# A change to a kernel

A Trainium2 kernel in Tile. Each change is traced through the code before it is run; then its result is given, and at the end why.

## The inputs

From the reference program:

~~~python
D_MODEL = 1024
BATCH = 1
SEQ = 1024
DEPTH = 2
N_MIXERS = 2
N_A_LAYERS = (DEPTH + 1) // 2
N_B_LAYERS = DEPTH // 2
NORM_EPS = 1e-5
D_FF = 4 * D_MODEL
N_MOD = 6
S5_WIDTH = D_MODEL
S5_GROUP = 16
S5_GROUPS = S5_WIDTH // S5_GROUP
S5_STATE = 64
S5_CHUNK = 128
S5_DT_MIN = 0.001
S5_DT_MAX = 0.1
M2_D_INNER = 2 * D_MODEL
M2_HEADDIM = 64
M2_HEADS = M2_D_INNER // M2_HEADDIM
M2_GROUPS = 4
M2_HPG = M2_HEADS // M2_GROUPS
M2_STATE = 128
M2_CONV = 4
M2_CHUNK = 128
M2_CONV_DIM = M2_D_INNER + 2 * M2_GROUPS * M2_STATE
M2_IN_DIM = M2_D_INNER + M2_CONV_DIM + M2_HEADS
M2_DT_MIN = 0.001
M2_DT_MAX = 0.1
kernel_name = 'hybrid_s5_ssd_adaln_trunk'
~~~

The reference program's inputs, by name, type and shape:

~~~text
x: float32 [1, 1024, 1024]
c: float32 [1, 1024]
ada_w: float32 [2, 1024, 6144]
ada_b: float32 [2, 6144]
norm_mix_g: float32 [2, 1024]
norm_mlp_g: float32 [2, 1024]
mlp_w1: float32 [2, 1024, 4096]
mlp_w2: float32 [2, 4096, 1024]
s5_w_in: float32 [1, 1024, 1024]
s5_lambda_re: float32 [1, 64, 64]
s5_lambda_im: float32 [1, 64, 64]
s5_log_dt: float32 [1, 64]
s5_b_re: float32 [1, 64, 64, 16]
s5_b_im: float32 [1, 64, 64, 16]
s5_c_re: float32 [1, 64, 16, 64]
s5_c_im: float32 [1, 64, 16, 64]
s5_d: float32 [1, 1024]
s5_w_glu: float32 [1, 1024, 2048]
s5_b_glu: float32 [1, 2048]
m2_w_in: float32 [1, 1024, 5152]
m2_conv_w: float32 [1, 4, 3072]
m2_conv_b: float32 [1, 3072]
m2_dt_bias: float32 [1, 32]
m2_a_log: float32 [1, 32]
m2_d: float32 [1, 32]
m2_norm_g: float32 [1, 2048]
m2_w_out: float32 [1, 2048, 1024]
final_norm_g: float32 [1024]
~~~

## The kernel

This version passes the check below.

~~~python
import math
import struct
from contextlib import ExitStack
from types import SimpleNamespace
import concourse.bass as bass
import concourse.tile as tile
from concourse import mybir
from concourse.masks import make_identity
from concourse._compat import with_exitstack
F32 = mybir.dt.float32
F32R = mybir.dt.float32r
I32 = mybir.dt.int32
AF = mybir.ActivationFunctionType
ALU = mybir.AluOpType
PSUM = bass.MemoryType.PSUM
DRAM = bass.MemoryType.DRAM
P = 128
D = 1024
L = 1024
HT = 512
KT = D // P
EPS = 1e-5
MAGIC = 12582912.0
TWO_PI = 6.283185
C_ADAB = 0
C_GMIX = 96
C_GMLP = 112
C_GFIN = 128
C_BGLU = 136
C_CONVW = 152
C_CONVB = 248
C_D = 272
C_NG = 288
C_N = 304
def bits(v):
    return struct.unpack("I", struct.pack("f", v))[0]
def unbits(v):
    return struct.unpack("f", struct.pack("I", v))[0]
def half_of(half):
    return slice(half * HT, half * HT + HT)
def blk(i, n=P):
    return slice(i * n, i * n + n)
def psum(K):
    K.turn += 1
    if K.wide and K.turn % 7 >= 4:
        return K.pw.tile([P, 512], F32, tag="pw", name="pd")
    return K.ps.tile([P, 512], F32, tag="ps", name="pd")
def psw(K):
    return K.pw.tile([P, 512], F32, tag="pw", name="pm")
def tmp(K, name):
    return K.tmp.tile([P, 512], F32, tag="t", bufs=6, name=name)
def split(K, hi, lo, src):
    K.nc.scalar.copy(hi, src)
    K.nc.vector.tensor_tensor(lo, src, hi.bitcast(F32), op=ALU.subtract)
def unit(K, src):
    raw = K.raw.tile([P, 1024], F32, tag="raw", name="raw")
    K.nc.sync.dma_start(raw, src)
    hi = K.wt.tile([P, 1024], F32R, tag="whi", name="whi")
    lo = K.wt.tile([P, 1024], F32R, tag="wlo", name="wlo")
    split(K, hi, lo, raw)
    return hi, lo
def mm3(K, ps, terms):
    n = len(terms)
    for i, (wh, wl, xh, xl) in enumerate(terms):
        K.nc.tensor.matmul(ps, wh, xh, start=i == 0, stop=False)
        K.nc.tensor.matmul(ps, wh, xl, start=False, stop=False)
        K.nc.tensor.matmul(ps, wl, xh, start=False, stop=i == n - 1)
def project(K, u, h, half):
    p = psum(K)
    wh, wl = u
    mm3(K, p, [(wh[:, blk(k)], wl[:, blk(k)], *h[k][half]) for k in range(KT)])
    return p
def rsqrt(K, y, v):
    V = K.nc.vector
    n = v.shape[1]
    i = K.tmp.tile([P, n], I32, tag="rsi", name="rsi")
    t = K.tmp.tile([P, n], F32, tag="rst", name="rst")
    V.tensor_scalar(i, v.bitcast(I32), 1, None, op0=ALU.logical_shift_right)
    V.tensor_scalar(i, i, -1, 0x5F3759DF, op0=ALU.mult, op1=ALU.add)
    yy = i.bitcast(F32)
    for _ in range(3):
        V.scalar_tensor_tensor(t, yy, -0.5, yy, op0=ALU.mult, op1=ALU.mult)
        V.tensor_tensor(t, t, v, op=ALU.mult)
        V.scalar_tensor_tensor(y, t, 1.5, yy, op0=ALU.add, op1=ALU.mult)
        yy = y
def pss(K):
    return K.pss.tile([P, 512], F32, tag="pss", name="pn")
def spread(K, y, bank=pss):
    pb = bank(K)
    for j in range(4):
        K.nc.tensor.matmul(pb[:, blk(j)], y[:, j:j + 1].to_broadcast([P, P]), K.ident, start=True, stop=True)
    return pb
def rstd_half(K, xs, bank=pss):
    nc = K.nc
    ss = K.tmp.tile([P, 512], F32, tag="ss", bufs=1, name="ss")
    for k, xa in enumerate(xs):
        if k == 0:
            nc.scalar.activation(ss, xa, AF.Square)
        else:
            sq = tmp(K, "sq")
            nc.scalar.activation(sq, xa, AF.Square)
            nc.vector.tensor_tensor(ss, ss, sq, op=ALU.add)
    pt = pss(K)
    for j in range(4):
        nc.tensor.matmul(pt[:, j:j + 1], ss[:, blk(j)], K.ones, start=True, stop=True)
    v = K.tmp.tile([P, 4], F32, tag="rsv", name="rsv")
    nc.vector.tensor_scalar(v, pt[:, 0:4], 1.0 / D, EPS, op0=ALU.mult, op1=ALU.add)
    y = K.tmp.tile([P, 4], F32, tag="rsy", name="rsy")
    rsqrt(K, y, v)
    return spread(K, y, bank)
def rstd_first(K, x, load):
    nc = K.nc
    pr = [psw(K), psw(K)]
    for k in range(KT):
        load(k)
        for f in range(2):
            sq = tmp(K, "sq")
            nc.scalar.activation(sq, x[k][f], AF.Square)
            nc.tensor.matmul(pr[f][0:1], K.ones, sq, start=k == 0, stop=k == KT - 1)
    row = K.wt.tile([P, 1024], F32, tag="whi", name="row")
    for f in range(2):
        nc.scalar.copy(row[0:1, half_of(f)], pr[f][0:1])
    pt = pss(K)
    for j in range(8):
        nc.tensor.matmul(pt[:, j:j + 1], row[0:1, blk(j)], K.ones[0:1], start=True, stop=True)
    v = K.tmp.tile([P, 8], F32, tag="rfv", name="rfv")
    nc.vector.tensor_scalar(v, pt[:, 0:8], 1.0 / D, EPS, op0=ALU.mult, op1=ALU.add)
    y = K.tmp.tile([P, 8], F32, tag="rfy", name="rfy")
    rsqrt(K, y, v)
    return [spread(K, y[:, f * 4:f * 4 + 4], b) for f, b in ((0, psw), (1, pss))]
def norm_half(K, x, h, half, G, sh):
    pb = rstd_half(K, [x[k][half] for k in range(KT)])
    h_half(K, h, half)
    for k in range(KT):
        norm_tile(K, x[k][half], h[k][half], pb, G[:, k:k + 1], sh[:, k:k + 1])
def norm_tile(K, x, h, pb, G, sh):
    nc = K.nc
    t = tmp(K, "nt")
    hi, lo = h
    nc.vector.scalar_tensor_tensor(t, x, G, pb, op0=ALU.mult, op1=ALU.mult)
    nc.scalar.activation(hi, t, AF.Identity, bias=sh)
    nc.vector.scalar_tensor_tensor(lo, t, sh, hi.bitcast(F32), op0=ALU.add, op1=ALU.subtract)
def h_tile(K, k, half, s, dtype=F32R):
    nm = f"h{k}{half}{'hl'[s]}"
    return K.hp.tile([P, HT], dtype, tag=nm, name=nm)
def h_half(K, h, half):
    for k in range(KT):
        h[k][half] = (h_tile(K, k, half, 0), h_tile(K, k, half, 1))
def h_new():
    return [[None, None] for _ in range(KT)]
def x_tiles(pool, order=range(KT)):
    x = h_new()
    for k in order:
        for f in range(2):
            x[k][f] = pool.tile([P, HT], F32, tag=f"x{k}{f}", name=f"x{k}{f}")
    return x
def x_load(K, x, src):
    for k in range(KT):
        for f in range(2):
            K.nc.sync.dma_start(x[k][f], src[k, :, half_of(f)])
def together(main, other, ratio):
    for _ in main:
        for _ in range(ratio):
            next(other, None)
def drain(gen):
    for _ in gen:
        pass
def mod_setup(K, c):
    nc = K.nc
    t = K.raw.tile([P, 1024], F32, tag="raw", name="craw")
    nc.sync.dma_start(t, c.to_broadcast([P, D]))
    K.cond = K.const.tile([P, D], F32, name="cond")
    nc.scalar.activation(K.cond, t, AF.Tanh, scale=0.5)
    nc.vector.scalar_tensor_tensor(K.cond, K.cond, 1.0, t, op0=ALU.add, op1=ALU.mult)
    cc, tc = K.tmp.tile([P, 8], F32, tag="cc", name="cc"), K.tmp.tile([P, 8], F32, tag="ct", name="ct")
    nc.sync.dma_start(cc, K.io.ccol)
    nc.scalar.activation(tc, cc, AF.Tanh, scale=0.5)
    K.condc = K.const.tile([P, 8], F32, name="condc")
    nc.vector.scalar_tensor_tensor(K.condc, tc, 1.0, cc, op0=ALU.add, op1=ALU.mult)
    K.mod = K.const.tile([P, 96], F32, name="mod")
    K.G = K.const.tile([P, 32], F32, name="G")
def mod_block(K, ada, i, j):
    nc = K.nc
    o = i * 48 + j * 8
    acc = K.tmp.tile([P, 8], F32, tag="macc", name="macc")
    for k in range(8):
        mod_dot(K, ada[i, j * 8 + k], acc[:, k:k + 1])
        if k < 7:
            yield
    m = K.mod[:, o:o + 8]
    nc.vector.scalar_tensor_tensor(
        m, acc, 0.5, K.cst[:, C_ADAB + o:C_ADAB + o + 8], op0=ALU.mult, op1=ALU.add
    )
    if j in (1, 4):
        s = i * 2 + (j == 4)
        g0 = (C_GMLP if j == 4 else C_GMIX) + i * 8
        nc.vector.scalar_tensor_tensor(
            K.G[:, s * 8:s * 8 + 8], m, 1.0, K.cst[:, g0:g0 + 8], op0=ALU.add, op1=ALU.mult
        )
    yield
def mod_dot(K, w, acc):
    r = K.raw.tile([P, 1024], F32, tag="raw", name="ada")
    K.nc.sync.dma_start(r, w)
    K.nc.vector.scalar_tensor_tensor(r, r, 1.0, K.cond, op0=ALU.mult, op1=ALU.mult, accum_out=acc)
def mod_first(K, ada, k):
    V = K.nc.vector
    pm = psw(K)
    for j in range(2):
        r = K.raw.tile([P, 1024], F32, tag="raw", name="ada")
        K.nc.sync.dma_start(r, ada[j * 8 + k])
        for i in range(KT):
            K.nc.tensor.matmul(
                pm[:, j:j + 1], r[:, blk(i)], K.condc[:, i:i + 1], start=i == 0, stop=i == KT - 1
            )
    m = K.mod[:, k:16:8]
    V.scalar_tensor_tensor(m, pm[:, 0:2], 0.5, K.cst[:, C_ADAB + k:C_ADAB + 16:8], op0=ALU.mult, op1=ALU.add)
    V.scalar_tensor_tensor(
        K.G[:, k:k + 1], K.mod[:, 8 + k:9 + k], 1.0, K.cst[:, C_GMIX + k:C_GMIX + k + 1], op0=ALU.add, op1=ALU.mult
    )
def mod_gate(K, ada, k):
    V = K.nc.vector
    acc = K.tmp.tile([P, 1], F32, tag="mac1", name="mac1")
    mod_dot(K, ada[0, 16 + k], acc)
    m = K.mod[:, 16 + k:17 + k]
    V.scalar_tensor_tensor(m, acc, 0.5, K.cst[:, C_ADAB + 16 + k:C_ADAB + 17 + k], op0=ALU.mult, op1=ALU.add)
    V.tensor_scalar(K.g1h[:, k:k + 1], m, 0.5, None, op0=ALU.mult)
def mods(K, ada, i, js):
    for j in js:
        yield from mod_block(K, ada, i, j)
def modv(K, i, j):
    return K.mod[:, i * 48 + j * 8:i * 48 + j * 8 + 8]
def mlp(K, apool, x, h, w1, w2, g2, mid):
    nc = K.nc
    for fg in range(8):
        us = [unit(K, w1[fg * 4 + i]) for i in range(4)]
        a = {}
        for f in range(2):
            for i in range(4):
                p = project(K, us[i], h, f)
                r, sq = tmp(K, "r"), tmp(K, "sq")
                hi = apool.tile([P, HT], F32R, tag="ah", name="ah", bufs=8)
                lo = apool.tile([P, HT], F32R, tag="al", name="al", bufs=8)
                nc.scalar.activation(r, p, AF.Relu)
                nc.scalar.activation(hi, r, AF.Square)
                nc.vector.tensor_tensor(sq, r, r, op=ALU.mult)
                nc.vector.tensor_tensor(lo, sq, hi.bitcast(F32), op=ALU.subtract)
                a[f, i] = (hi, lo)
        yield
        us = [unit(K, w2[fg, i]) for i in range(4)]
        for f in range(2):
            for m in range(KT):
                accumulate(K, us, a, f, m, x, g2)
            if fg == 7:
                mid(f)
        yield
def accumulate(K, us, a, f, m, x, gate, to=None):
    p = psum(K)
    wh, wl = us[m // 2]
    o = (m % 2) * 4
    mm3(K, p, [(wh[:, blk(o + k)], wl[:, blk(o + k)], *a[f, k]) for k in range(4)])
    o = (to or x)[m][f]
    K.nc.vector.scalar_tensor_tensor(o, p, gate[:, m:m + 1], x[m][f], op0=ALU.mult, op1=ALU.add)
def exp_acc(K, pool, x, n, minus_one=False):
    V = K.nc.vector
    def T(nm, dt=F32):
        return pool.tile([P, n], dt, tag=f"ea_{nm}{n}", bufs=1, name=f"ea_{nm}")
    xc, k, r, p, ki = T("xc"), T("k"), T("r"), T("p"), T("ki", I32)
    e = T(f"e{int(minus_one)}")
    V.tensor_scalar(xc, x, -87.0, 88.0, op0=ALU.max, op1=ALU.min)
    V.tensor_scalar(k, xc, 1.4426950408889634, MAGIC, op0=ALU.mult, op1=ALU.add)
    V.tensor_scalar(k, k, MAGIC, None, op0=ALU.subtract)
    V.scalar_tensor_tensor(r, k, -0.693359375, xc, op0=ALU.mult, op1=ALU.add)
    V.scalar_tensor_tensor(r, k, 2.12194440e-4, r, op0=ALU.mult, op1=ALU.add)
    fact = [1.0 / math.factorial(i) for i in range(9)]
    V.tensor_scalar(p, r, fact[8], fact[7], op0=ALU.mult, op1=ALU.add)
    for i in range(6, 0, -1):
        V.tensor_tensor(p, p, r, op=ALU.mult)
        V.tensor_scalar(p, p, fact[i], None, op0=ALU.add)
    V.tensor_tensor(p, p, r, op=ALU.mult)
    V.tensor_scalar(k, k, 127.0, None, op0=ALU.add)
    V.tensor_copy(ki, k)
    V.tensor_scalar(ki, ki, 23, None, op0=ALU.logical_shift_left)
    s = ki.bitcast(F32)
    V.tensor_tensor(p, p, s, op=ALU.mult)
    V.tensor_tensor(e, p, s, op=ALU.add)
    if not minus_one:
        return e
    m1 = T("m1")
    V.scalar_tensor_tensor(m1, s, -1.0, p, op0=ALU.add, op1=ALU.add)
    return e, m1
def sines(K, out, t, turn, bias, u):
    V = K.nc.vector
    V.tensor_scalar(u, t, turn, MAGIC, op0=ALU.add, op1=ALU.add)
    V.scalar_tensor_tensor(u, u, MAGIC, t, op0=ALU.subtract, op1=ALU.subtract)
    K.nc.scalar.activation(out, u, AF.Sin, bias=bias, scale=-TWO_PI)
def s5_tables(K, keep, pool, lam):
    nc, V, S = K.nc, K.nc.vector, SimpleNamespace()
    def T(nm, n=64):
        return pool.tile([P, n], F32, name=nm, tag=nm, bufs=1)
    def KT_(nm, n=64):
        return keep.tile([P, n], F32, name=nm, tag=nm, bufs=1)
    Lm = pool.tile([P, 3, 64], F32, name="lam", tag="lam", bufs=1)
    nc.sync.dma_start(Lm, lam.rearrange("a p g -> p a g"))
    re, im, ld = Lm[:, 0], Lm[:, 1], Lm[:, 2]
    o = {}
    for nm, top, bot in (("1", 0.25, 0.0), ("2", 0.5, 0.25)):
        t, b = KT_("o" + nm, 1), KT_("b" + nm, 1)
        V.memset(t[0:64], top)
        V.memset(t[64:128], bot)
        V.tensor_scalar(b, t, TWO_PI, None, op0=ALU.mult)
        o[nm] = (t, b)
    S.sgn, S.nsgn, S.quarter = KT_("sgn", 1), KT_("nsgn", 1), KT_("quarter", 1)
    V.memset(S.sgn[0:64], 1.0)
    V.memset(S.sgn[64:128], -1.0)
    V.tensor_scalar(S.nsgn, S.sgn, -TWO_PI, None, op0=ALU.mult)
    V.memset(S.quarter, TWO_PI / 4)
    dt = exp_acc(K, pool, ld, 64)
    a, th = T("a"), T("th")
    V.tensor_tensor(a, re, dt, op=ALU.mult)
    V.tensor_tensor(th, im, dt, op=ALU.mult)
    m1, em1 = exp_acc(K, pool, a, 64, minus_one=True)
    k, rt = T("thk"), T("rt")
    V.tensor_scalar(k, th, 1 / (2 * math.pi), MAGIC, op0=ALU.mult, op1=ALU.add)
    V.tensor_scalar(k, k, MAGIC, None, op0=ALU.subtract)
    c1 = 6.28125
    c2 = unbits(bits(2 * math.pi - c1) & 0xFFFFF000)
    c3 = 2 * math.pi - c1 - c2
    V.scalar_tensor_tensor(rt, k, -c1, th, op0=ALU.mult, op1=ALU.add)
    V.scalar_tensor_tensor(rt, k, -c2, rt, op0=ALU.mult, op1=ALU.add)
    V.scalar_tensor_tensor(rt, k, -c3, rt, op0=ALU.mult, op1=ALU.add)
    V.tensor_scalar(rt, rt, 1 / (2 * math.pi), None, op0=ALU.mult)
    mag = pool.tile([P, 64, 9], F32, name="mag", tag="mag", bufs=1)
    V.memset(mag[:, :, 0], 1.0)
    V.tensor_copy(mag[:, :, 1], m1)
    for j in range(2, 9):
        V.tensor_tensor(mag[:, :, j], mag[:, :, j - 1], m1, op=ALU.mult)
    S.rho = KT_("rho")
    V.tensor_copy(S.rho, mag[:, :, 8])
    it = pool.tile([P, 132], I32, name="iti", tag="iti", bufs=1)
    nc.gpsimd.iota(it, pattern=[[1, 132]], base=0, channel_multiplier=0)
    S.iota = KT_("iota", 132)
    V.tensor_copy(S.iota, it)
    ph = pool.tile([P, 64, 9], F32, name="ph", tag="ph", bufs=1)
    V.tensor_tensor(
        ph,
        S.iota[:, 0:9].unsqueeze(1).to_broadcast([P, 64, 9]),
        rt.unsqueeze(2).to_broadcast([P, 64, 9]),
        op=ALU.mult,
    )
    S.R = []
    for nm in "12":
        r = keep.tile([P, 64, 9], F32, name="R" + nm, tag="R" + nm, bufs=1)
        u = pool.tile([P, 64, 9], F32, name="su", tag="su", bufs=1)
        sines(K, r, ph, *o[nm], u)
        V.tensor_tensor(r, r, mag, op=ALU.mult)
        S.R.append(r)
    S.phi, kk = KT_("phi"), T("phik")
    V.tensor_scalar(kk, rt, 8.0, MAGIC, op0=ALU.mult, op1=ALU.add)
    V.tensor_scalar(kk, kk, MAGIC, None, op0=ALU.subtract)
    V.scalar_tensor_tensor(S.phi, rt, 8.0, kk, op0=ALU.mult, op1=ALU.subtract)
    s2, nr, ni = T("s2"), T("nr"), T("ni")
    nc.scalar.activation(s2, rt, AF.Sin, scale=TWO_PI / 2)
    nc.scalar.activation(ni, rt, AF.Sin, scale=TWO_PI)
    V.tensor_tensor(s2, s2, s2, op=ALU.mult)
    V.tensor_tensor(s2, s2, m1, op=ALU.mult)
    V.scalar_tensor_tensor(nr, s2, -2.0, em1, op0=ALU.mult, op1=ALU.add)
    V.tensor_tensor(ni, ni, m1, op=ALU.mult)
    den, t = T("den"), T("dent")
    V.tensor_tensor(den, re, re, op=ALU.mult)
    V.tensor_tensor(t, im, im, op=ALU.mult)
    V.tensor_tensor(den, den, t, op=ALU.add)
    V.reciprocal(den, den)
    S.q = []
    for x1, y1, op in ((nr, ni, ALU.add), (ni, nr, ALU.subtract)):
        q, t2 = KT_(f"q{len(S.q)}"), T(f"qt{len(S.q)}")
        V.tensor_tensor(q, x1, re, op=ALU.mult)
        V.tensor_tensor(t2, y1, im, op=ALU.mult)
        V.tensor_tensor(q, q, t2, op=op)
        V.tensor_tensor(q, q, den, op=ALU.mult)
        S.q.append(q)
    S.d = KT_("s5d")
    nc.sync.dma_start(S.d[0:16], K.io.s5_d)
    return S
def s5_gen(K, S, pool, outp, m):
    nc, V, io = K.nc, K.nc.vector, K.io
    def TT(o, a, b, op):
        V.tensor_tensor(o, a, b, op=op)
    def T(shape, tag, bufs=1):
        return pool.tile(shape, F32, name=tag, tag=tag, bufs=bufs)
    def O(shape, tag, bufs=2):
        return outp.tile(shape, F32, name=tag, tag=tag, bufs=bufs)
    BC = T([P, 4, 8, 16], "BC")
    nc.sync.dma_start(BC, io.s5_bc[m])
    Bs, Cs = BC[:, 0:2], BC[:, 2:4]
    gs = blk(m, 8)
    q = [t[:, gs].unsqueeze(2).to_broadcast([P, 8, 16]) for t in S.q]
    bb = T([P, 2, 8, 16], "bb")
    for i, op in ((0, ALU.subtract), (1, ALU.add)):
        bt = T([P, 8, 16], "bt")
        TT(bb[:, i], Bs[:, 0], q[i], ALU.mult)
        TT(bt, Bs[:, 1], q[1 - i], ALU.mult)
        TT(bb[:, i], bb[:, i], bt, op)
    V.tensor_scalar(Cs, Cs, S.sgn, None, op0=ALU.mult)
    def cplx(out, X, Y1, Y2):
        sh = [P, 8, 16, 8]
        t = T(sh, "ct")
        TT(out, X[:, 0].unsqueeze(3).to_broadcast(sh), Y1.unsqueeze(2).to_broadcast(sh), ALU.mult)
        TT(t, X[:, 1].unsqueeze(3).to_broadcast(sh), Y2.unsqueeze(2).to_broadcast(sh), ALU.mult)
        TT(out, out, t, ALU.add)
    R1, R2 = [r[:, gs, :] for r in S.R]
    G = SimpleNamespace()
    ET = T([P, 8, 16, 8], "ET")
    cplx(ET, bb, R1[:, :, 7::-1], R2[:, :, 7::-1])
    G.Fa = O([P, 8, 16, 8], "Fa")
    cplx(G.Fa, Cs, R1[:, :, 1:9], R2[:, :, 1:9])
    G.Fb = O([P, 8, 16, 8], "Fb")
    nc.sync.dma_start(G.Fb[0:64], G.Fa[64:128])
    nc.sync.dma_start(G.Fb[64:128], G.Fa[0:64])
    F0 = T([P, 8, 16], "F0")
    nc.scalar.copy(F0[0:64], Cs[0:64, 0])
    nc.scalar.copy(F0[64:128], Cs[64:128, 1])
    G.E = O([P, 8, 192], "E")
    kp = K.raw.tile([P, 1024], F32, tag="raw", name="kp")[0:16].rearrange("p (t g h) -> p t g h", t=8, g=8)
    p0 = psw(K)
    for g in range(8):
        nc.tensor.matmul(p0[0:16, blk(g, 16)], ET[:, g, :, 7], F0[:, g], start=True, stop=True)
    dI = T([16, 8, 16], "dI")
    TT(
        dI,
        K.ident[0:16, 0:16].unsqueeze(1).to_broadcast([16, 8, 16]),
        S.d[0:16, gs].unsqueeze(2).to_broadcast([16, 8, 16]),
        ALU.mult,
    )
    TT(kp[:, 0], dI, p0[0:16, 0:128].rearrange("p (g h) -> p g h", g=8), ALU.add)
    for qd in range(2):
        qs = blk(qd, 4)
        pe, pk = psum(K), psum(K)
        for g in range(4):
            gg = qd * 4 + g
            nc.tensor.transpose(pe[:, blk(g)], ET[:, gg].rearrange("p h s -> p (h s)"), K.ident)
            nc.tensor.matmul(
                pk[0:16, blk(g)], ET[:, gg, :, 7], G.Fa[:, gg].rearrange("p h t -> p (h t)"), start=True, stop=True
            )
        pe3 = pe.rearrange("p (g s) -> p g s", g=4)
        nc.scalar.copy(G.E[:, qs, 0:128], pe3)
        nc.scalar.copy(G.E[:, qs, 128:192], pe3[:, :, 0:64])
        pk4 = pk[0:16, :].rearrange("p (g h t) -> p t g h", g=4, t=8)
        for t in range(7):
            nc.scalar.copy(kp[:, t + 1, qs, :], pk4[:, t])
    ks = K.kscr[m % 2]
    row = ks[:, :, 0:1024]
    skew = bass.AP(tensor=row.tensor, offset=row.offset, ap=[[8 * 2048, 16], [2048 + 128, 8], [1, 1024]])
    nc.sync.dma_start(skew, kp.rearrange("p t g h -> p (t g h)").unsqueeze(1).to_broadcast([16, 8, 1024]))
    M = K.wt.tile([P, 1024], F32, tag="whi", name="M")
    nc.sync.dma_start(M, row.rearrange("h s x -> (h s) x"))
    G.M = O([P, 8, 16, 8], "Mp")
    nc.scalar.copy(G.M, M.rearrange("p (t g h) -> p g h t", t=8, g=8))
    t, u = T([P, 8, 128], "tph"), T([P, 8, 128], "su")
    for g in range(8):
        nc.scalar.activation(t[:, g, :], S.iota[:, 0:128], AF.Identity, scale=S.phi[:, m * 8 + g:m * 8 + g + 1])
    V.tensor_scalar(u, t, MAGIC, None, op0=ALU.add)
    V.scalar_tensor_tensor(u, u, MAGIC, t, op0=ALU.subtract, op1=ALU.subtract)
    G.co = K.wt.tile([P, 1024], F32, tag="wlo", name="co").rearrange("p (g c) -> p g c", g=8)
    G.si = K.wt.tile([P, 1024], F32, tag="whi", name="si").rearrange("p (g c) -> p g c", g=8)
    nc.scalar.activation(G.si, u, AF.Sin, scale=S.nsgn)
    nc.scalar.activation(t, u, AF.Abs)
    nc.scalar.activation(G.co, t, AF.Sin, scale=-TWO_PI, bias=S.quarter)
    return G
def s5_uproj(K, h, w):
    nc = K.nc
    for m in range(KT):
        u = unit(K, w[m])
        us = K.raw.tile([P, 1024], F32, tag="raw", name="us").rearrange("p (s c) -> p s c", s=8)
        for f in range(2):
            p = project(K, u, h, f)
            nc.scalar.copy(us[:, :, blk(f, 64)], p.rearrange("p (c s) -> p s c", s=8))
        nc.sync.dma_start(K.uscr[m], us)
        yield
def s5_main(K, S, G, m):
    nc, V = K.nc, K.nc.vector
    def TT(o, a, b, op):
        V.tensor_tensor(o, a, b, op=op)
    def quad(t):
        return t.rearrange("p (g c) -> p g c", g=4)
    U = K.wt.tile([P, 1024], F32, tag="wlo", name="U").rearrange("p (g c) -> p g c", g=8)
    nc.sync.dma_start(U, K.uscr[m].rearrange("(g h) s c -> (h s) g c", h=16))
    for qd in range(2):
        g0 = m * 8 + qd * 4
        qs = blk(qd, 4)
        p1, p2 = psw(K), psw(K)
        for g in range(4):
            gg = qd * 4 + g
            nc.tensor.matmul(p1[:, blk(g)], G.E[:, gg, 0:128], U[:, gg, :], start=True, stop=True)
            nc.tensor.matmul(p2[:, blk(g)], G.E[:, gg, 64:192], U[:, gg, :], start=True, stop=True)
        qa, qb = quad(tmp(K, "qa")), quad(tmp(K, "qb"))
        TT(qa, quad(p1), G.co[:, qs], ALU.mult)
        TT(qb, quad(p2), G.si[:, qs], ALU.mult)
        TT(qa, qa, qb, ALU.add)
        for g in range(4):
            V.tensor_tensor_scan(
                qb[:, g, :], S.rho[:, g0 + g:g0 + g + 1].to_broadcast([P, 128]), qa[:, g, :], 0.0,
                op0=ALU.mult, op1=ALU.add,
            )
        r1, r2 = quad(tmp(K, "r1")), quad(tmp(K, "r2"))
        TT(r1, qb, G.co[:, qs], ALU.mult)
        TT(r2, qb, G.si[:, qs], ALU.mult)
        py = psw(K)
        for g in range(4):
            gg = qd * 4 + g
            o = py[:, blk(g)]
            later = py[:, g * P + 1:g * P + P]
            nc.tensor.matmul(o, G.M[:, gg].rearrange("p h t -> p (h t)"), U[:, gg, :], start=True, stop=False)
            for F, r in ((G.Fa, r1), (G.Fb, r2)):
                nc.tensor.matmul(
                    later, F[:, gg].rearrange("p h t -> p (h t)"), r[:, g, 0:127], start=False, stop=F is G.Fb
                )
        gy = tmp(K, "gy")
        nc.scalar.activation(gy, py, AF.Gelu_apprx_tanh)
        nc.sync.dma_start(K.gscr[m, qs].rearrange("g h t c -> (h t) g c"), quad(gy))
        yield
def s5_gather(K, g, m):
    nc, V = K.nc, K.nc.vector
    t = K.raw.tile([P, 1024], F32, tag="raw", name="gfm").rearrange("p (t c) -> p t c", t=8)
    nc.sync.dma_start(t, K.gscr[m].rearrange("g h t c -> (g h) t c"))
    for f in range(2):
        g[m][f] = (h_tile(K, m, f, 0), h_tile(K, m, f, 1))
        hi, lo = [a.rearrange("p (c t) -> p t c", t=8) for a in g[m][f]]
        src = t[:, :, blk(f, 64)]
        nc.scalar.copy(hi, src)
        V.tensor_tensor(lo, src, hi.bitcast(F32), op=ALU.subtract)
def glu(K, x, g, w, ada, mid):
    nc, V = K.nc, K.nc.vector
    bg = K.cst[:, C_BGLU:C_BGLU + 16]
    for mg in range(4):
        us = [unit(K, w[i]) for i in (2 * mg, 8 + 2 * mg, 2 * mg + 1, 9 + 2 * mg)]
        for i in range(2):
            mod_gate(K, ada, 2 * mg + i)
        for f in range(2):
            for i in range(2):
                m = 2 * mg + i
                pv = project(K, us[2 * i], g, f)
                pg = project(K, us[2 * i + 1], g, f)
                t, y = tmp(K, "gt"), tmp(K, "gv")
                nc.scalar.activation(t, pg, AF.Tanh, bias=K.bgh[:, m:m + 1], scale=0.5)
                V.tensor_scalar(t, t, 1.0, K.g1h[:, m:m + 1], op0=ALU.add, op1=ALU.mult)
                V.scalar_tensor_tensor(y, pv, bg[:, m:m + 1], t, op0=ALU.add, op1=ALU.mult)
                V.tensor_tensor(x[m][f], x[m][f], y, op=ALU.add)
            if mg == 3:
                mid(f)
        yield
def ssd_setup(K, keep, pool, h):
    nc, V, S, io = K.nc, K.nc.vector, SimpleNamespace(), K.io
    def TT(o, a, b, op):
        V.tensor_tensor(o, a, b, op=op)
    def T(nm, sh=(P, 256), dt=F32):
        return pool.tile(list(sh), dt, name=nm, tag=nm, bufs=1)
    def KP(nm, sh=(P, 256)):
        return keep.tile(list(sh), F32, name=nm, tag=nm, bufs=1)
    S.tri = KP("tri", (P, P))
    V.memset(S.tri, 1.0)
    nc.gpsimd.affine_select(
        S.tri, S.tri, pattern=[[1, P]], compare_op=ALU.is_ge, fill=0.0, base=0, channel_multiplier=-1
    )
    ones = T("ones", (P, P))
    V.memset(ones, 1.0)
    raw, wh, wl = T("wdt"), T("wdth", dt=F32R), T("wdtl", dt=F32R)
    nc.sync.dma_start(raw, io.w_dt)
    split(K, wh, wl, raw)
    al = T("al", (P, 32))
    nc.sync.dma_start(al, io.a_log.to_broadcast([P, 32]))
    db = T("db", (32, 1))
    nc.sync.dma_start(db, io.dt_bias)
    dtf = T("dtf", (32, 1024))
    for f in range(2):
        p = psum(K)
        mm3(K, p[0:32], [(wh[:, blk(k, 32)], wl[:, blk(k, 32)], *h[k][f]) for k in range(KT)])
        nc.scalar.activation(dtf[:, half_of(f)], p[0:32], AF.Identity, bias=db)
    pt = psum(K)
    for c in range(8):
        nc.tensor.transpose(pt[:, blk(c, 32)], dtf[:, blk(c)], K.ident[0:32, 0:32])
    v, na = T("v"), T("na")
    V.tensor_copy(v, pt[:, 0:256])
    V.tensor_scalar(na, v, -1.0, None, op0=ALU.mult)
    TT(na, na, v, ALU.min)
    e = exp_acc(K, pool, na, 256)
    z, z2, p = T("z"), T("z2"), T("pp")
    V.tensor_scalar(z, e, 2.0, None, op0=ALU.add)
    V.reciprocal(z, z)
    TT(z, z, e, ALU.mult)
    TT(z2, z, z, ALU.mult)
    V.tensor_scalar(p, z2, 2.0 / 17, 2.0 / 15, op0=ALU.mult, op1=ALU.add)
    for n in (13, 11, 9, 7, 5, 3, 1):
        TT(p, p, z2, ALU.mult)
        V.tensor_scalar(p, p, 2.0 / n, None, op0=ALU.add)
    TT(p, p, z, ALU.mult)
    S.dt = KP("dt")
    V.scalar_tensor_tensor(S.dt, v, 0.0, p, op0=ALU.max, op1=ALU.add)
    ea = exp_acc(K, pool, al, 32)
    V.tensor_scalar(ea, ea, -1.0, None, op0=ALU.mult)
    adt = T("adt")
    w = [P, 8, 32]
    TT(
        adt.rearrange("p (c h) -> p c h", c=8), S.dt.rearrange("p (c h) -> p c h", c=8),
        ea.unsqueeze(1).to_broadcast(w), ALU.mult,
    )
    pc, pr = psum(K), psum(K)
    nc.tensor.matmul(pc[:, 0:256], S.tri, adt, start=True, stop=True)
    nc.tensor.matmul(pc[:, 256:512], ones, adt, start=True, stop=True)
    for i in range(2):
        nc.tensor.matmul(pr[:, blk(i)], adt[:, blk(i)], S.tri, start=True, stop=True)
    S.cs, S.ncs, S.cdec, S.ddt = KP("cs"), KP("ncs"), KP("cdec"), KP("ddt")
    V.tensor_copy(S.cs, pc[:, 0:256])
    V.tensor_scalar(S.ncs, S.cs, -1.0, None, op0=ALU.mult)
    nc.scalar.activation(S.cdec, pc[:, 256:512], AF.Exp)
    TT(S.ddt, pc[:, 256:512], S.cs, ALU.subtract)
    nc.scalar.activation(S.ddt, S.ddt, AF.Exp)
    TT(S.ddt, S.ddt, S.dt, ALU.mult)
    rows = T("rows")
    nc.scalar.copy(rows, pr[:, 0:256])
    for i in range(2):
        nc.sync.dma_start(K.csr[blk(i), :], rows[:, blk(i)])
    return S
def ssd_proj(K, pool, h, g):
    nc, V, io = K.nc, K.nc.vector, K.io
    for i in [16 + g, 20 + g] + [g * 4 + j for j in range(4)]:
        u = unit(K, io.w_xbc[i])
        cr = pool.tile([P, 3 + L], F32, tag="cr", name="cr", bufs=2)
        acc = pool.tile([P, L], F32, tag="cacc", name="cacc", bufs=2)
        V.memset(cr[:, 0:3], 0.0)
        for f in range(2):
            p = project(K, u, h, f)
            nc.scalar.copy(cr[:, 3 + f * HT:3 + f * HT + HT], p)
            nc.scalar.activation(
                acc[:, half_of(f)], p, AF.Identity, scale=K.cw[:, i, 3:4], bias=K.cb[:, i:i + 1]
            )
        for t in range(3):
            V.scalar_tensor_tensor(acc, cr[:, t:t + L], K.cw[:, i, t:t + 1], acc, op0=ALU.mult, op1=ALU.add)
        for f in range(2):
            a = acc[:, half_of(f)]
            th = tmp(K, "cth")
            nc.scalar.activation(th, a, AF.Tanh)
            V.scalar_tensor_tensor(a, th, 1.0, a, op0=ALU.add, op1=ALU.mult)
        nc.sync.dma_start(K.xscr[i], acc)
        yield
    for j in range(4):
        u = unit(K, io.w_z[g * 4 + j])
        for f in range(2):
            p = project(K, u, h, f)
            th, zs = tmp(K, "zth"), tmp(K, "zs")
            nc.scalar.activation(th, p, AF.Tanh, scale=0.5)
            V.scalar_tensor_tensor(zs, th, 1.0, p, op0=ALU.add, op1=ALU.mult)
            nc.sync.dma_start(K.zscr[g * 4 + j, :, half_of(f)], zs)
        yield
def ssd_group(K, S, pool, g):
    nc, V = K.nc, K.nc.vector
    dcol = K.cst[:, C_D:C_D + 16]
    def TT(o, a, b, op):
        V.tensor_tensor(o, a, b, op=op)
    def T(nm, sh, bufs=1):
        return pool.tile(sh, F32, name=nm, tag=nm, bufs=bufs)
    prev = None
    for c in range(8):
        tk = blk(c)
        c0 = c * 32 + g * 8
        hc = slice(c0, c0 + 8)
        gj = slice(g * 4, g * 4 + 4)
        xs, zs, bc = T("xs", [P, 4, P], 2), T("zl", [P, 4, P], 2), T("bc", [P, 2, P], 2)
        cb = T("csb", [P, 8, P], 1)
        nc.sync.dma_start(bc, K.xscr[16 + g:24:4, :, tk].rearrange("j p t -> p j t"))
        nc.sync.dma_start(cb, K.csr[hc, :].unsqueeze(0).to_broadcast([P, 8, P]))
        nc.sync.dma_start(xs, K.xscr[gj, :, tk].rearrange("j p t -> p j t"))
        nc.sync.dma_start(zs, K.zscr[gj, :, tk].rearrange("j p t -> p j t"))
        px, pb = psw(K), psw(K)
        for j in range(4):
            nc.tensor.transpose(px[:, blk(j)], xs[:, j, :], K.ident)
        nc.tensor.transpose(pb[:, 0:128], bc[:, 0, :], K.ident)
        nc.tensor.matmul(pb[:, 128:256], bc[:, 0, :], bc[:, 1, :], start=True, stop=True)
        bt, cm = T("bt", [P, P]), T("cm", [P, P])
        nc.scalar.copy(bt, pb[:, 0:128])
        TT(cm, pb[:, 128:256], S.tri, ALU.mult)
        Lm = T("L", [P, 8, P], 2)
        for r in range(8):
            if r < K.nact:
                nc.scalar.activation(Lm[:, r, :], cb[:, r, :], AF.Relu, bias=S.cs[:, c0 + r:c0 + r + 1], scale=-1.0)
            else:
                V.tensor_scalar(Lm[:, r, :], cb[:, r, :], S.ncs[:, c0 + r:c0 + r + 1], 0.0, op0=ALU.add, op1=ALU.min)
        if K.nact:
            nc.scalar.activation(Lm[:, 0:K.nact, :], Lm[:, 0:K.nact, :], AF.Exp, scale=-1.0)
        if K.nact < 8:
            nc.scalar.activation(Lm[:, K.nact:8, :], Lm[:, K.nact:8, :], AF.Exp)
        TT(Lm, Lm, cm.unsqueeze(1).to_broadcast([P, 8, P]), ALU.mult)
        px3 = px.rearrange("p (r q) -> p r q", r=8)
        w = [P, 8, 64]
        xdt, dx = T("xdt", w, 2), T("dx", w)
        TT(xdt, px3, S.dt[:, hc].unsqueeze(2).to_broadcast(w), ALU.mult)
        TT(dx, px3, S.ddt[:, hc].unsqueeze(2).to_broadcast(w), ALU.mult)
        py = psw(K)
        for r in range(8):
            o = (r % 2) * 64
            nc.tensor.matmul(py[o:o + 64, blk(r // 2)], xdt[:, r, :], Lm[:, r, :], start=True, stop=True)
        y = T("y", [P, 4, P], 1)
        for j in range(4):
            V.scalar_tensor_tensor(
                y[:, j, :], xs[:, j, :], dcol[:, g * 4 + j:g * 4 + j + 1], py[:, blk(j)], op0=ALU.mult, op1=ALU.add
            )
        if c > 0:
            ec = T("ec", [P, 4, P])
            nc.scalar.activation(ec[0:64], cb[0:64, 0:8:2, :], AF.Exp)
            nc.scalar.activation(ec[64:128], cb[64:128, 1:8:2, :], AF.Exp)
            po = psw(K)
            for j in range(4):
                nc.tensor.matmul(po[:, blk(j)], prev[:, blk(j)], bc[:, 1, :], start=True, stop=True)
            TT(ec, ec, po.rearrange("p (j t) -> p j t", j=4), ALU.mult)
            TT(y, y, ec, ALU.add)
        yz = T("yz", [P, 4, P], 2)
        TT(yz, y, zs, ALU.mult)
        nc.sync.dma_start(K.yscr[gj, :, tk].rearrange("j p t -> p j t"), yz)
        sq = T("ysq", [P, 512])
        nc.scalar.activation(sq, yz.rearrange("p j t -> p (j t)"), AF.Square)
        pq = psw(K)
        for j in range(4):
            nc.tensor.matmul(pq[:, 0:1], sq[:, blk(j)], K.ones, start=j == 0, stop=j == 3)
        V.tensor_copy(K.ssq[:, g * 8 + c:g * 8 + c + 1], pq[:, 0:1])
        if c < 7:
            pst = psw(K)
            nc.tensor.matmul(pst, bt, dx.rearrange("p r q -> p (r q)"), start=True, stop=True)
            new = T("st", [P, 512], 2)
            if c == 0:
                nc.scalar.copy(new, pst)
            else:
                TT(
                    new.rearrange("p (r q) -> p r q", r=8), prev.rearrange("p (r q) -> p r q", r=8),
                    S.cdec[:, hc].unsqueeze(2).to_broadcast(w), ALU.mult,
                )
                TT(new, new, pst, ALU.add)
            prev = new
        yield
def ssd_out(K, x, g, gate, to=None, mid=None):
    nc, V = K.nc, K.nc.vector
    ng = K.cst[:, C_NG:C_NG + 16]
    us = [unit(K, K.io.w_out[g * 4 + i]) for i in range(4)]
    v = K.tmp.tile([P, 8], F32, tag="ov", name="ov")
    y = K.tmp.tile([P, 8], F32, tag="oy", name="oy")
    V.tensor_scalar(v, K.ssq[:, blk(g, 8)], 1.0 / 512, 4 * EPS, op0=ALU.mult, op1=ALU.add)
    rsqrt(K, y, v)
    a = {}
    for f in range(2):
        pb = spread(K, y[:, f * 4:f * 4 + 4])
        for j in range(4):
            yr = tmp(K, "yr")
            nc.sync.dma_start(yr, K.yscr[g * 4 + j, :, half_of(f)])
            V.scalar_tensor_tensor(yr, yr, ng[:, g * 4 + j:g * 4 + j + 1], pb, op0=ALU.mult, op1=ALU.mult)
            a[f, j] = (h_tile(K, j, f, 0), h_tile(K, j, f, 1))
            split(K, *a[f, j], yr)
        yield
    for f in range(2):
        for m in range(KT):
            accumulate(K, us, a, f, m, x, gate, to)
            if m % 4 == 3:
                yield
        if mid:
            mid(f)
@with_exitstack
def trunk(ctx: ExitStack, tc: tile.TileContext, io, out):
    nc = tc.nc
    K = SimpleNamespace(nc=nc, tc=tc, io=io, turn=0, wide=False, nact=8)
    def perm(name, **kw):
        return ctx.enter_context(tc.tile_pool(name=name, **kw))
    K.const = perm("const", bufs=1)
    K.tmp = perm("tmp", bufs=2)
    K.raw = perm("raw", bufs=4)
    K.wt = perm("wt", bufs=5)
    K.ps = perm("ps", bufs=4, space=PSUM)
    K.pw = perm("pw", bufs=3, space=PSUM)
    K.pss = perm("pss", bufs=1, space=PSUM)
    K.hp = perm("hp", bufs=1)
    dr = perm("dr", bufs=1, space=DRAM)
    def scr(name, shape):
        return dr.tile(shape, F32, name=name)
    K.uscr = scr("uscr", [8, P, 8, 128])
    K.kscr = [scr(f"kscr{i}", [16, 8, 2048]) for i in range(2)]
    K.gscr = scr("gscr", [8, 8, 16, 8, 128])
    K.csr = scr("csr", [256, P])
    K.xscr = scr("xscr", [24, P, L])
    K.zscr = scr("zscr", [16, P, L])
    K.yscr = scr("yscr", [16, P, L])
    K.rscr = scr("rscr", [8, P, L])
    def right(name):
        return tc.alloc_tile_pool(name=name, bufs=1, side="right", reuse_waits="tile")
    def mlp_pools(s):
        ap = right("a" + s)
        for t in ("ah", "al"):
            ap.tile([P, HT], F32R, tag=t, name=t, bufs=8)
        return ap, right("x" + s)
    K.cst = K.const.tile([P, C_N], F32, name="cst")
    nc.sync.dma_start(K.cst, io.cst)
    mod_setup(K, io.c)
    K.ident = K.const.tile([P, P], F32, name="ident")
    make_identity(nc, K.ident)
    K.ones = K.const.tile([P, 1], F32, name="ones")
    nc.vector.memset(K.ones, 1.0)
    K.g1h = K.const.tile([P, 8], F32, name="g1h")
    K.bgh = K.const.tile([P, 8], F32, name="bgh")
    nc.vector.tensor_scalar(K.bgh, K.cst[:, C_BGLU + 8:C_BGLU + 16], 0.5, None, op0=ALU.mult)
    conv = K.const.tile([P, 120], F32, name="conv")
    nc.vector.tensor_scalar(conv, K.cst[:, C_CONVW:C_CONVW + 120], 0.5, None, op0=ALU.mult)
    K.cw = conv[:, 0:96].rearrange("p (i t) -> p i t", t=4)
    K.cb = conv[:, 96:120]
    K.ssq = K.const.tile([P, 32], F32, name="ssq")
    K.wide = True
    keep5 = right("keep5")
    xp = right("x0")
    x0 = [xp.tile([P, 1024], F32, tag=f"x0{k}", name=f"x0{k}") for k in range(KT)]
    x = [[t[:, half_of(f)] for f in range(2)] for t in x0]
    t5 = right("tab5")
    pb = rstd_first(K, x, lambda k: nc.sync.dma_start(x0[k], io.x[k]))
    S = s5_tables(K, keep5, t5, io.lam)
    t5.release()
    h = h_new()
    for f in range(2):
        h_half(K, h, f)
    for k in range(KT):
        mod_first(K, io.ada0, k)
        for f in range(2):
            norm_tile(K, x[k][f], h[k][f], pb[f], K.G[:, k:k + 1], K.mod[:, k:k + 1])
    xp.release()
    main5 = right("main5")
    gen5 = right("gen5")
    z = tmp(K, "kz")
    nc.vector.memset(z, 0.0)
    for ks in K.kscr:
        nc.sync.dma_start(ks.rearrange("h s (r x) -> (h s) r x", r=4), z.unsqueeze(1).to_broadcast([P, 4, 512]))
    K.wide = False
    g = h_new()
    up = s5_uproj(K, h, io.s5_w_in)
    G = {}
    def ahead(m):
        if m < 8:
            next(up)
            G[m] = s5_gen(K, S, gen5, main5, m)
    ahead(0)
    ahead(1)
    for m in range(8):
        drain(s5_main(K, S, G[m], m))
        ahead(m + 2)
        if m >= 6:
            for i in range(4 * (m - 6), 4 * (m - 6) + 4):
                s5_gather(K, g, i)
    gen5.release()
    main5.release()
    keep5.release()
    K.wide = True
    ap, xa = mlp_pools("0")
    x = x_tiles(xa, range(KT - 1, -1, -1))
    x_load(K, x, io.x)
    h = h_new()
    mod0 = mods(K, io.ada, 0, (3, 4, 5))
    for _ in glu(K, x, g, io.s5_w_glu, io.ada, lambda f: norm_half(K, x, h, f, K.G[:, 8:16], modv(K, 0, 3))):
        for _ in range(6):
            next(mod0, None)
    drain(mod0)
    mod1 = mods(K, io.ada, 1, (0, 1, 2, 3, 4, 5))
    h1 = h_new()
    def mid(f):
        norm_half(K, x, h1, f, K.G[:, 16:24], modv(K, 1, 0))
        for k in range(KT):
            nc.sync.dma_start(K.rscr[k, :, half_of(f)], x[k][f])
    for _ in mlp(K, ap, x, h, io.w1[0], io.w2[0], modv(K, 0, 5), mid):
        for _ in range(4):
            next(mod1, None)
    drain(mod1)
    xa.release()
    ap.release()
    K.wide = False
    h = h1
    keep1 = right("keep1")
    cp = right("conv")
    pr = ssd_proj(K, cp, h, 0)
    for _ in range(4):
        next(pr)
    t1 = right("tab1")
    S = ssd_setup(K, keep1, t1, h)
    t1.release()
    sp = right("ssd")
    drain(pr)
    for gr in range(3):
        pr = ssd_proj(K, cp, h, gr + 1)
        together(ssd_group(K, S, sp, gr), pr, 1)
        drain(pr)
    x = [[h_tile(K, 4 + m % 4, f, m // 4, F32) for f in range(2)] for m in range(KT)]
    x_load(K, x, K.rscr)
    g1 = modv(K, 1, 2)
    outs = (s for gr in range(3) for s in ssd_out(K, x, gr, g1))
    together(ssd_group(K, S, sp, 3), outs, 2)
    drain(outs)
    sp.release()
    cp.release()
    keep1.release()
    K.wide = True
    ap, xa = mlp_pools("1")
    x1 = x_tiles(xa)
    h = h_new()
    drain(ssd_out(K, x, 3, g1, x1, lambda f: norm_half(K, x1, h, f, K.G[:, 24:32], modv(K, 1, 3))))
    def final(f):
        pb = rstd_half(K, [x1[k][f] for k in range(KT)])
        for k in range(KT):
            t = tmp(K, "ot")
            gf = K.cst[:, C_GFIN + k:C_GFIN + k + 1]
            nc.vector.scalar_tensor_tensor(t, x1[k][f], gf, pb, op0=ALU.mult, op1=ALU.mult)
            nc.sync.dma_start(out[k, :, half_of(f)], t)
    drain(mlp(K, ap, x1, h, io.w1[1], io.w2[1], modv(K, 1, 5), final))
    xa.release()
    ap.release()
def layout(i):
    import numpy as np
    def units(w):
        m = w.shape[1] // P
        return w.reshape(KT, P, m, P).transpose(2, 1, 0, 3).reshape(m, P, 1024)
    def pairs(w):
        n = w.shape[0] // 512
        return w.reshape(n, 4, P, 4, 2, P).transpose(0, 3, 2, 4, 1, 5).reshape(n, 4, P, 1024)
    def cols(v):
        return v.reshape(-1, P).T
    def both(a):
        return np.concatenate([a, a], axis=0)
    def states(re, im):
        o = np.stack([both(re.transpose(1, 0, 2)), both(im.transpose(1, 0, 2))], 1)
        return o.reshape(P, 2, 8, 8, 16).transpose(2, 0, 1, 3, 4)
    w_in = i["m2_w_in"][0]
    small = [
        cols(i["ada_b"]), cols(i["norm_mix_g"]), cols(i["norm_mlp_g"]), cols(i["final_norm_g"]),
        cols(i["s5_b_glu"][0]),
        i["m2_conv_w"][0].reshape(4, 24, P).transpose(2, 1, 0).reshape(P, 96),
        cols(i["m2_conv_b"][0]), cols(np.repeat(i["m2_d"][0], 64)), cols(i["m2_norm_g"][0]),
    ]
    a = {
        "x": i["x"][0].T.reshape(KT, P, L),
        "c": i["c"],
        "ccol": cols(i["c"][0]),
        "ada0": units(i["ada_w"][0][:, :2048]),
        "ada": i["ada_w"].transpose(0, 2, 1).reshape(2, 48, P, D),
        "cst": np.concatenate(small, axis=1),
        "lam": np.stack([
            both(i["s5_lambda_re"][0].T), both(i["s5_lambda_im"][0].T),
            np.broadcast_to(i["s5_log_dt"][0][None], (P, 64)),
        ]),
        "s5_bc": np.concatenate([
            states(i["s5_b_re"][0], i["s5_b_im"][0]),
            states(i["s5_c_re"][0].transpose(0, 2, 1), i["s5_c_im"][0].transpose(0, 2, 1)),
        ], axis=2),
        "s5_d": i["s5_d"][0].reshape(64, 16).T,
        "s5_w_in": units(i["s5_w_in"][0]),
        "s5_w_glu": units(i["s5_w_glu"][0]),
        "w1": np.stack([units(w) for w in i["mlp_w1"]]),
        "w2": np.stack([pairs(w) for w in i["mlp_w2"]]),
        "w_z": units(w_in[:, :2048]),
        "w_xbc": units(w_in[:, 2048:5120]),
        "w_dt": w_in[:, 5120:].reshape(KT, P, 32).transpose(1, 0, 2).reshape(P, 256),
        "w_out": pairs(i["m2_w_out"][0]).reshape(16, P, 1024),
        "dt_bias": i["m2_dt_bias"][0].reshape(32, 1),
        "a_log": i["m2_a_log"],
    }
    return {k: np.ascontiguousarray(v) for k, v in a.items()}
def kernel(**inputs):
    import numpy as _np
    import concourse.bacc as _bacc
    from concourse.bass_utils import run_bass_kernel_spmd as _run
    nc = _bacc.Bacc("TRN2", target_bir_lowering=False, num_devices=1)
    arrays = layout({k: _np.asarray(v) for k, v in inputs.items()})
    io = SimpleNamespace()
    for name, a in arrays.items():
        setattr(io, name, nc.dram_tensor(f"in_{name}", a.shape, mybir.dt.from_np(a.dtype), kind="ExternalInput").ap())
    out = nc.dram_tensor("out", (KT, P, L), F32, kind="ExternalOutput").ap()
    with tile.TileContext(nc) as tc:
        trunk(tc, io, out)
    r = _run(nc, [{f"in_{k}": v for k, v in arrays.items()}], core_ids=[0])
    return _np.ascontiguousarray(r.results[0]["out"].reshape(D, L).T)[None]
~~~

## The check

Each version is built for the chip and then run in the instruction-level simulator with its race detector on. The run must end, and the outputs must be finite and agree with the reference within bounds. A version can fail by a data race, a semaphore race, a deadlock, NaN or inf, wrong values, a read of memory that it has not written, or a refusal by the build. The simulator fills memory that was never written with NaN and refuses most reads of bytes that still belong to an earlier tile. Tile gives a tile its slot at its first write; tiles of one tag take their slots in the order in which the code first writes them, while other ready work may be reordered; a deadlock over slots is found when the kernel is built.

## Change 1, to the kernel above

~~~diff
--- before.py
+++ after.py
@@ -117,29 +117,25 @@
             sq = tmp(K, "sq")
             nc.scalar.activation(sq, x[k][f], AF.Square)
             nc.tensor.matmul(pr[f][0:1], K.ones, sq, start=k == 0, stop=k == KT - 1)
-    row = K.wt.tile([P, 1024], F32, tag="whi", name="row")
-    for f in range(2):
-        nc.scalar.copy(row[0:1, half_of(f)], pr[f][0:1])
-    pt = pss(K)
-    for j in range(8):
-        nc.tensor.matmul(pt[:, j:j + 1], row[0:1, blk(j)], K.ones[0:1], start=True, stop=True)
+    pt = columns(K, pr, 8)
     v = K.tmp.tile([P, 8], F32, tag="rfv", name="rfv")
     nc.vector.tensor_scalar(v, pt[:, 0:8], 1.0 / D, EPS, op0=ALU.mult, op1=ALU.add)
     y = K.tmp.tile([P, 8], F32, tag="rfy", name="rfy")
     rsqrt(K, y, v)
-    return [spread(K, y[:, f * 4:f * 4 + 4], b) for f, b in ((0, psw), (1, pss))]
+    return [spread(K, y[:, f * 4:f * 4 + 4], psw) for f in range(2)]
 def norm_half(K, x, h, half, G, sh):
     pb = rstd_half(K, [x[k][half] for k in range(KT)])
     h_half(K, h, half)
     for k in range(KT):
         norm_tile(K, x[k][half], h[k][half], pb, G[:, k:k + 1], sh[:, k:k + 1])
 def norm_tile(K, x, h, pb, G, sh):
-    nc = K.nc
     t = tmp(K, "nt")
+    K.nc.vector.scalar_tensor_tensor(t, x, G, pb, op0=ALU.mult, op1=ALU.mult)
+    shift_split(K, t, h, sh)
+def shift_split(K, t, h, sh):
     hi, lo = h
-    nc.vector.scalar_tensor_tensor(t, x, G, pb, op0=ALU.mult, op1=ALU.mult)
-    nc.scalar.activation(hi, t, AF.Identity, bias=sh)
-    nc.vector.scalar_tensor_tensor(lo, t, sh, hi.bitcast(F32), op0=ALU.add, op1=ALU.subtract)
+    K.nc.scalar.activation(hi, t, AF.Identity, bias=sh)
+    K.nc.vector.scalar_tensor_tensor(lo, t, sh, hi.bitcast(F32), op0=ALU.add, op1=ALU.subtract)
 def h_tile(K, k, half, s, dtype=F32R):
     nm = f"h{k}{half}{'hl'[s]}"
     return K.hp.tile([P, HT], dtype, tag=nm, name=nm)
@@ -202,21 +198,30 @@
     r = K.raw.tile([P, 1024], F32, tag="raw", name="ada")
     K.nc.sync.dma_start(r, w)
     K.nc.vector.scalar_tensor_tensor(r, r, 1.0, K.cond, op0=ALU.mult, op1=ALU.mult, accum_out=acc)
-def mod_first(K, ada, k):
-    V = K.nc.vector
-    pm = psw(K)
-    for j in range(2):
+def columns(K, rows, n):
+    nc = K.nc
+    row = K.wt.tile([P, 1024], F32, tag="whi", name="row")
+    for f, r in enumerate(rows):
+        nc.scalar.copy(row[0:1, half_of(f)], r[0:1])
+    pt = pss(K)
+    for j in range(n):
+        nc.tensor.matmul(pt[:, j:j + 1], row[0:1, blk(j)], K.ones[0:1], start=True, stop=True)
+    return pt
+def mod_first(K, ada, j):
+    nc, V = K.nc, K.nc.vector
+    rows = [psum(K), psum(K)]
+    for k in range(KT):
         r = K.raw.tile([P, 1024], F32, tag="raw", name="ada")
-        K.nc.sync.dma_start(r, ada[j * 8 + k])
-        for i in range(KT):
-            K.nc.tensor.matmul(
-                pm[:, j:j + 1], r[:, blk(i)], K.condc[:, i:i + 1], start=i == 0, stop=i == KT - 1
+        nc.sync.dma_start(r, ada[j, k])
+        for f in range(2):
+            nc.tensor.matmul(
+                rows[f][0:1], K.condc[:, k:k + 1], r[:, half_of(f)], start=k == 0, stop=k == KT - 1
             )
-    m = K.mod[:, k:16:8]
-    V.scalar_tensor_tensor(m, pm[:, 0:2], 0.5, K.cst[:, C_ADAB + k:C_ADAB + 16:8], op0=ALU.mult, op1=ALU.add)
-    V.scalar_tensor_tensor(
-        K.G[:, k:k + 1], K.mod[:, 8 + k:9 + k], 1.0, K.cst[:, C_GMIX + k:C_GMIX + k + 1], op0=ALU.add, op1=ALU.mult
-    )
+    pt = columns(K, rows, 8)
+    js = slice(j * 8, j * 8 + 8)
+    V.scalar_tensor_tensor(K.mod[:, js], pt[:, 0:8], 0.5, K.cst[:, C_ADAB:C_ADAB + 16][:, js], op0=ALU.mult, op1=ALU.add)
+    if j:
+        V.scalar_tensor_tensor(K.G[:, 0:8], K.mod[:, js], 1.0, K.cst[:, C_GMIX:C_GMIX + 8], op0=ALU.add, op1=ALU.mult)
 def mod_gate(K, ada, k):
     V = K.nc.vector
     acc = K.tmp.tile([P, 1], F32, tag="mac1", name="mac1")
@@ -293,14 +298,12 @@
     V.tensor_scalar(u, t, turn, MAGIC, op0=ALU.add, op1=ALU.add)
     V.scalar_tensor_tensor(u, u, MAGIC, t, op0=ALU.subtract, op1=ALU.subtract)
     K.nc.scalar.activation(out, u, AF.Sin, bias=bias, scale=-TWO_PI)
-def s5_tables(K, keep, pool, lam):
+def s5_tables(K, keep, pool, Lm):
     nc, V, S = K.nc, K.nc.vector, SimpleNamespace()
     def T(nm, n=64):
         return pool.tile([P, n], F32, name=nm, tag=nm, bufs=1)
     def KT_(nm, n=64):
         return keep.tile([P, n], F32, name=nm, tag=nm, bufs=1)
-    Lm = pool.tile([P, 3, 64], F32, name="lam", tag="lam", bufs=1)
-    nc.sync.dma_start(Lm, lam.rearrange("a p g -> p a g"))
     re, im, ld = Lm[:, 0], Lm[:, 1], Lm[:, 2]
     o = {}
     for nm, top, bot in (("1", 0.25, 0.0), ("2", 0.5, 0.25)):
@@ -813,16 +816,21 @@
     x0 = [xp.tile([P, 1024], F32, tag=f"x0{k}", name=f"x0{k}") for k in range(KT)]
     x = [[t[:, half_of(f)] for f in range(2)] for t in x0]
     t5 = right("tab5")
+    Lm = t5.tile([P, 3, 64], F32, name="lam", tag="lam", bufs=1)
+    nc.sync.dma_start(Lm, io.lam.rearrange("a p g -> p a g"))
     pb = rstd_first(K, x, lambda k: nc.sync.dma_start(x0[k], io.x[k]))
-    S = s5_tables(K, keep5, t5, io.lam)
-    t5.release()
+    mod_first(K, io.ada0, 1)
+    for f in range(2):
+        for k in range(KT):
+            nc.vector.scalar_tensor_tensor(x[k][f], x[k][f], K.G[:, k:k + 1], pb[f], op0=ALU.mult, op1=ALU.mult)
+    mod_first(K, io.ada0, 0)
     h = h_new()
     for f in range(2):
         h_half(K, h, f)
-    for k in range(KT):
-        mod_first(K, io.ada0, k)
-        for f in range(2):
-            norm_tile(K, x[k][f], h[k][f], pb[f], K.G[:, k:k + 1], K.mod[:, k:k + 1])
+        for k in range(KT):
+            shift_split(K, x[k][f], h[k][f], K.mod[:, k:k + 1])
+    S = s5_tables(K, keep5, t5, Lm)
+    t5.release()
     xp.release()
     main5 = right("main5")
     gen5 = right("gen5")
@@ -937,7 +945,7 @@
         "x": i["x"][0].T.reshape(KT, P, L),
         "c": i["c"],
         "ccol": cols(i["c"][0]),
-        "ada0": units(i["ada_w"][0][:, :2048]),
+        "ada0": i["ada_w"][0][:, :2048].reshape(KT, P, 2, D).transpose(2, 0, 1, 3),
         "ada": i["ada_w"].transpose(0, 2, 1).reshape(2, 48, P, D),
         "cst": np.concatenate(small, axis=1),
         "lam": np.stack([
~~~

### Trace

1. The diff, in order.
 - `rstd_first`: the row copies and eight transposing matmuls move into `columns`. The second `spread` goes to `psw` instead of `pss`.
 - `norm_tile`: its last two lines become `shift_split`.
 - `columns`: new; one `whi` slot and one `pss` bank.
 - `mod_first(K, ada, j)`: now per j; takes two `psum(K)` banks, eight `raw` loads, then `columns`. Writes `K.mod[:, js]` and, for j=1, `K.G[:, 0:8]`.
 - `s5_tables`: receives `Lm` ready made.
 - `trunk`: `Lm` is loaded early; `x` is scaled in place; the shift follows; the tables and `t5.release()` come after.
 - `layout`: `ada0` becomes a [2, 8, 128, 1024] array.

2. Layout of `ada0`. The slice [1024, 2048] is reshaped to (8, 128, 2, 1024), that is (k, p, j, n), and transposed by (2, 0, 1, 3) to (j, k, p, n). `ada[j, k]` is [128, 1024]: input rows k*128+p, output columns j*1024+n. It fills `r` [P, 1024] exactly. The host calls `ascontiguousarray`, and the DRAM shape comes from the array.

3. Do the matmuls contract the right index? `nc.tensor.matmul(rows[f][0:1], K.condc[:, k:k + 1], r[:, half_of(f)], ...)`: lhsT is [128, 1], rhs [128, 512], out [1, 512], one full bank of fp32. `ccol = cols(c[0])` puts c[k*128+p] at [p, k], matching row p of `ada[j, k]`. At k=0 start is true, at k=3 neither flag, at k=7 stop. The two halves interleave but lie in different tiles, hence different banks, so neither start clears the other's bits. The result is the sum over all 1024 inputs of 2*silu(c)*W; the 0.5 afterwards restores it.

4. `columns(K, rows, 8)`. The copies write `row[0, 0:512]` and `row[0, 512:1024]` on partition 0. The matmuls read only `row[0:1, blk(j)]`, so the unwritten partitions 1 to 127 are never read. Column 0 gets n=p, column 3 gets n=384+p, column 7 gets n=896+p. `K.ones[0:1]` is [1, 1], memset before. Each column is a closed group with start=True; a start clears bits in the bank and not data, as the Trainium skill states in its PSUM page, and no column is added to later. `pt[:, 0:8]` is thus fully written.

5. Bias and gain indices. For j=1, `js` is 8:16: `K.mod[:, 8:16]` takes `cst[:, 8:16]`, the same bias as the old `C_ADAB + k:C_ADAB + 16:8` at its second element. G is (mod+1) times `cst[:, 96:104]`, as before. For j=0, `js` is 0:8 and `if j:` skips G. Later G writes for block 0 use s=1, columns 8:16, so nothing overwrites 0:8. Each Vector instruction here has at most one PSUM tensor.

6. Could the PSUM slots deadlock? `pw` has three. The order of first writes is pr0, pr1, pb0, pb1. pb0 takes the third; pb1 needs a slot of pr0 or pr1, and both are finished once the row copies have run, which precede `pt`, `v`, `y` and the spreads. In `mod_first(K, io.ada0, 1)`, `K.turn` becomes 1 and 2, so both rows are in `ps`. In `mod_first(K, io.ada0, 0)` it becomes 3 (`ps`) and 4; with `K.wide` true, 4 % 7 >= 4 sends that tile to `pw`. Two slots may still hold pb0 and pb1, but the third is free after pr1's copy. Even in a strict rotation it is pr1's slot that comes round. No cycle.

7. `pss` with one slot: the pt of `rstd_first` ends at the read into `v`; the next pt begins in `mod_first(1)` and ends at the mod write; then that of `mod_first(0)`. None needs a later one. Had pb[1] stayed in `pss`, the pt of `mod_first(1)` would have waited on the scaling, which needs G from that pt; the move to `psw` removes that cycle.

8. Shifted turn. `K.turn` is 4 higher from here on. With `wide` false all tiles go to `ps` regardless. In the later wide phases (`glu`, `mlp`, last `ssd_out`) the pattern of ps and pw shifts. `glu` holds at most pv and pg before evacuation, `accumulate` one; norms use `pss`. No phase holds a `pw` tile until a later one is available, so the shift is harmless.

9. Is in-place scaling of `x` safe? `scalar_tensor_tensor(x[k][f], x[k][f], K.G[:, k:k + 1], pb[f], ...)` reads and writes the same elements at the same positions, with pb in PSUM. The Square reads by ScalarE come earlier and are tracked as a write-after-read; pb depends on all of them anyway. Does anyone want the raw x later? `glu` uses new `x_tiles` with `x_load(K, x, io.x)` from DRAM, so the residual stays unscaled. `shift_split` gives hi = round(t+sh) and lo = t+sh-hi, formerly from `t`; same arithmetic.

10. `h_half(K, h, f)` runs before `shift_split` for that f, so every tuple exists. All 16 pairs are written: k=0..7 for f=0, then for f=1. `s5_uproj` reads them afterwards.

11. `Lm` lives in `t5`, written by its DMA before `s5_tables` reads it; `t5` is released after the last table. The stack order t5, xp holds, and `keep5` stays open as before. Space: keep5, x0 and tab5 coexisted already; h is in the permanent `hp` pool. That `main5` and `gen5` reuse released bytes is still covered by tracked waits per tile.

12. `wt` and `raw`: three `row` tiles in total in five `whi` slots; sixteen raw loads rotate over four, each freed by its two matmuls. Nothing holds a raw slot while waiting for a later raw tile. `columns` is defined at module level after its caller, resolved at call time; `psum` and `pss` are not shadowed inside it. `norm_tile` no longer uses `nc` or `hi`.

13. Weighing: the indices, transposed layout and slot lifetimes all close. The riskiest new access is the `pw` tile of `mod_first(0)` while both pb tiles may live; it closes on `nc.scalar.copy(row[0:1, half_of(f)], r[0:1])`, which ends pr1. The forecast is a pass.

Verdict before the run: it passes the check (chance of passing: 92 in 100).

### Result

The version passed the check.

## Why change 1 passed

A near version deadlocked:

~~~text
DeadlockException: Deadlock detected!
Tile dI_836 (needed by I-837, InstTensorTensor from kernel.py::390) is waiting for a slot of tag 'dI' (without tag= or offset=, a tile's tag is its name) of pool 'gen5' (bufs=1); all of that tag's slots are held by dI_674.
Tile pn_270 (needed by I-271, InstMatmult from kernel.py::208) is waiting for a slot of tag 'pss' of pool 'pss' (bufs=1); all of that tag's slots are held by pn_228.
Tile BC_797 (needed by I-798, InstDMACopy from kernel.py::396) is waiting for a slot of tag 'BC' (without tag= or offset=, a tile's tag is its name) of pool 'gen5' (bufs=1); all of that tag's slots are held by BC_635.
[cut]
~~~

From that version to this one:

~~~diff
--- before.py
+++ after.py
@@ -123,5 +123,5 @@
     y = K.tmp.tile([P, 8], F32, tag="rfy", name="rfy")
     rsqrt(K, y, v)
-    return [spread(K, y[:, f * 4:f * 4 + 4], b) for f, b in ((0, psw), (1, pss))]
+    return [spread(K, y[:, f * 4:f * 4 + 4], psw) for f in range(2)]
 def norm_half(K, x, h, half, G, sh):
     pb = rstd_half(K, [x[k][half] for k in range(KT)])
~~~

The riskiest place is the single `pss` bank. `mod_first(K, io.ada0, 1)` calls `columns`, whose `pt = pss(K)` must be read before `K.G[:, 0:8]` exists. The scaling that last reads `pb[f]` needs `K.G[:, k:k + 1]`. A `pb[1]` held in `pss` would therefore wait for G, G for `pt`, and `pt` for the slot of `pb[1]`.

The line `return [spread(K, y[:, f * 4:f * 4 + 4], psw) for f in range(2)]` keeps both broadcasts out of that pool. `pw` has three slots. `pr[0]` and `pr[1]` end at the row copies, so the two broadcasts leave one slot for the fourth `psum` tile, the only one of the four that goes to `pw`.

The near version differs only in `((0, psw), (1, pss))`. Its message says `pn_270`, needed by a matmul, waits for tag `pss`, held by `pn_228`. Likely these are the `pt` of `mod_first` with j=1 and `pb[1]`. The `dI` and `BC` entries are likely consequences further on.

In the starting kernel the same `pss` broadcast was safe: its `mod_first` used only `psw(K)`, so G never needed the bank. The deciding rule fits the code (`bufs=1`) and the message: a slot is free only after its tile's last use.

On a chip. No chip run of this version is shown, and a pass in the simulator leaves that open.

The trace in hindsight. The forecast was right. Step 7 decided it, naming the very cycle the near version met; step 6 closed the three `pw` slots, and its turns 1 to 4 recount correctly.

Step 8 is false where it says "No phase holds a `pw` tile until a later one is available": in `glu`, `pv` is read only after `t`, which comes from the later `pg`, and both can lie in `pw`. At most two of its three slots are then needed by that pair, so the phase is still safe.

Step 11 closes the reuse by `main5` and `gen5` on "tracked waits", builder behaviour that is not printed beyond `reuse_waits="tile"`; the pass settles that doubt for the simulator only.

To carry over. When a helper starts using a one-slot PSUM pool, check whether any tile still live in that pool can be consumed only after the helper's own result exists.
